# A change to a kernel

A Trainium2 kernel in raw Bass. Each change is traced through the code before it is run; then its result is given, and at the end why.

## The inputs

From the reference program:

~~~python
D_MODEL = 1024
BATCH = 1
SEQ = 256
DEPTH = 1
DEC_BATCH = 8
DEC_SEQ = 4
PAST_LEN = 1024
PAGE_SIZE = 128
MLA_HEADS = 8
MLA_NOPE = 64
MLA_ROPE = 32
MLA_V = 64
Q_LORA = 384
KV_LORA = 256
MLA_SCALE = (MLA_NOPE + MLA_ROPE) ** -0.5
DSA_HEADS = 8
DSA_KV_HEADS = 2
DSA_HEAD_DIM = 64
DSA_SCALE = DSA_HEAD_DIM ** -0.5
IDX_HEADS = 8
IDX_DIM = 64
IDX_ROPE = 32
IDX_TOPK_MAX = 256
IDX_W_SCALE = (IDX_HEADS * IDX_DIM) ** -0.5
REL_BUCKETS = 32
REL_MAX_DIST = 128
PEER_HEADS = 8
PEER_NKEYS = 128
PEER_EXPERTS = PEER_NKEYS * PEER_NKEYS
PEER_QDIM = 256
PEER_HALF = PEER_QDIM // 2
PEER_TOPK = 16
PEER_CHUNK = 256
ROPE_THETA = 10000.0
NORM_EPS = 1e-6
Q_BLOCK = 128
SPLITS = (Q_LORA, KV_LORA, MLA_ROPE, DSA_HEADS * DSA_HEAD_DIM, DSA_KV_HEADS * DSA_HEAD_DIM,
          DSA_KV_HEADS * DSA_HEAD_DIM, IDX_HEADS * IDX_DIM, IDX_DIM, IDX_HEADS)
D_IN = sum(SPLITS)
MIX_WIDTH = MLA_HEADS * MLA_V + DSA_HEADS * DSA_HEAD_DIM
kernel_name = 'hybrid_mla_dsa_peer_step'
~~~

The reference program's inputs, by name, type and shape:

~~~text
x_prompt: float32 [1, 256, 1024]
x_sample: float32 [8, 4, 1024]
cache_ckv: float32 [1, 80, 128, 256]
cache_krope: float32 [1, 80, 128, 32]
cache_k: float32 [1, 80, 128, 2, 64]
cache_v: float32 [1, 80, 128, 2, 64]
cache_kidx: float32 [1, 80, 128, 64]
page_table: int32 [8, 8]
rel_bias: float32 [32, 8]
g_attn: float32 [1, 1024]
w_in: float32 [1, 1024, 2024]
g_q: float32 [1, 384]
w_uq: float32 [1, 384, 768]
g_kv: float32 [1, 256]
w_uk: float32 [1, 256, 8, 64]
w_uv: float32 [1, 256, 8, 64]
w_out: float32 [1, 1024, 1024]
g_ffn: float32 [1, 1024]
w_pq: float32 [1, 1024, 2048]
peer_keys: float32 [1, 8, 2, 128, 128]
peer_u: float32 [1, 16384, 1024]
peer_v: float32 [1, 16384, 1024]
g_final: float32 [1024]
~~~

## The kernel

This version passes the check below. Parts that the changes do not touch are left out, as marked.

~~~python
import math
from contextlib import ExitStack
import numpy as np
import concourse.bass as bass
from concourse import mybir
F32 = mybir.dt.float32
U32 = mybir.dt.uint32
I32 = mybir.dt.int32
ALU = mybir.AluOpType
ACT = mybir.ActivationFunctionType
AX = mybir.AxisListType
DM, SEQ, NB, NT, PAST, PAGE = 1024, 256, 8, 4, 1024, 128
# ... lines 13 to 25 left out
KEYS, EXPERTS, PTOP = 128, 128 * 128, 16
P = [128, 128, NB * NT]
ROW0 = [0, 128, 256]
SPL = [QL, KVL, ROPE, NH * HD, KG * HD, KG * HD, NH * IDX, IDX, NH]
OFF = [sum(SPL[:i]) for i in range(len(SPL))]
O_CQ, O_CKV, O_KR, O_QB, O_KB, O_VB, O_QI, O_KI, O_WI = OFF
DIN = sum(SPL)
ZC = [512, 512, 512, DIN - 1536]
SK = PAST + NB * NT
UC = [(0, 512), (512, 512), (1024, NB * NT)]
NEG = -1e30
TAKEN = -3e38
GU = 1156
WD = 383
WS = 1031
FIRST_IN, HOT_IN, POST_IN, CONSTS_IN = 16 * 2, 16 * 2, 16 * 6, 16 * 13
NRING = 6
# ... lines 43 to 52 stand in the diff
CHOOSE, EARLY = 2, 18
PRELOADED = 4
SLOTS = [128, 128, 32]
BASE = [sum(SLOTS[:t]) for t in range(3)]
FRONT = 5 * W_IN + 4 * W_HEADS + 8 * W_PQ + 16 * CHOOSE
SHARES = [12 * CHOOSE, FRONT + 12 + 9 * W_PROMPT, FRONT + 3 * W_INDEX + 2 * STEPS * sum(W_MID.values())]
FIRST_SLOT = [0, EARLY, 128, 256]
def free(ap, *dims):
    return bass.AP(ap.tensor, ap.offset, [list(ap.ap[0])] + [list(d) for d in dims])
def build(nc, inp, cst, out, scr_b, scr_d, scr_s, scr_z1, scr_z2):
    ctx = ExitStack()
    with ctx:
        def sb(name, shape, dt=F32):
            return ctx.enter_context(nc.sbuf_tensor(name, shape, dt))
        def sem(name):
            return ctx.enter_context(nc.semaphore(name))
        ident = sb("ident", [128, 128])
# ... lines 70 to 92 left out
        x = [x_b[t % 2] for t in range(3)]
        xr = sb("xr", [128, PAIR, DM])
        eid = [sb(f"eid{t}", [128, SLOTS[t]], U32) for t in range(3)]
        gate = [sb(f"gate{t}", [128, SLOTS[t]]) for t in range(3)]
        ckv_nat = sb("ckv_nat", [128, 3, KVL])
        v_nat = sb("v_nat", [128, 3, 128])
        ckv_t = sb("ckv_t", [128, 2, 288])
        kk_t = sb("kk_t", [QKD, 288])
        kb_t = sb("kb_t", [128, 288])
        small = sb("small", [128, 128 + NB * NPG])
        page_sb = small[0:1, 128:128 + NB * NPG].bitcast(I32)
        rows = sb("rows", [128, RU + RV, DM])
        rows_f = rows[:, :, :].rearrange("p a b -> p (a b)")
        v_ring = [rows[:, i, :] for i in range(RV)]
        u_ring = [rows[:, RV + i, :] for i in range(RU)]
        spread = [sb(f"spread{i}", [128, PAIR, WIDE]) for i in range(RD)]
        dots = sb("dots", [128, RC])
        gelus = sb("gelus", [128, RC])
        wts = sb("wts", [128, RC])
        wflat = sb("wring", [128, NW * 8 * CW])
        wring = [wflat[:, i * 8 * CW:(i + 1) * 8 * CW].rearrange("p (k c) -> p k c", c=CW) for i in range(NW)]
        zflat = sb("z", [128, 2048])
        z = zflat[:, 0:DIN]
        xt_f = sb("xt", [128, 1024])
        xt = [xt_f[:, 0:8 * P[t]].rearrange("p (k n) -> p k n", k=8) for t in range(3)]
        mix_f = sb("mix_t", [128, 1024])
        xn2 = mix_f
        mix_t = [mix_f[:, 0:8 * P[t]].rearrange("p (k n) -> p k n", k=8) for t in range(3)]
        ql_f = sb("ql_t", [128, 2048])
        ql_t = ql_f[:, :].rearrange("p (c h n) -> p c h n", c=2, h=NH)
        qq_t = sb("qq_t", [QKD, NH, 128])
        qn_t = sb("qn_t", [128, HR, 128])
        qb_t = sb("qb_t", [128, HR, 128])
        cq_t = qn_t[:, 0:3, :]
        qp_t = [qb_t, qn_t]
        shared = sb("shared", [128, SHARED])
        used = [0]
        def carve(base, at, parts, *shape):
            n = int(np.prod(shape))
            a = base[0:parts, at:at + n]
            if len(shape) == 1:
# ... lines 134 to 153 left out
        o_t = zflat[:, :].rearrange("p (c h n) -> p c h n", c=2, h=NH)
        pages_f = [zflat[:, :], wflat[:, 0:2048], wflat[:, 2048:4096]]
# ... lines 156 to 159 left out
        nat_i = [carve(wflat, 2048 * i, 128, 4, NB * IDX) for i in range(2)]
# ... lines 161 to 174 left out
        ql_s = carve(ql_f, 0, 128, 2, NB, 32)
        i_s = carve(ql_f, 512, 32, SK)
        q_rope_s = carve(ql_f, 1568, 128, GRP, 128)
# ... lines 178 to 193 left out
        cand = ql_f[:, 0:512].rearrange("p (h c) -> p h c", h=2)
        hot = ql_f[:, 512:1024].rearrange("p (s c) -> p s c", c=16)
        lodge = [f.rearrange("p (k c) -> p k c", k=8) for f in
                 (rows_f[:, 0:4096], rows_f[:, 4096:8192], rows_f[:, 8192:12288], wflat[:, :])]
        LODGED = [[("in", 0), ("out", 0), ("pq", 2)], [("in", 1), ("out", 1), ("pq", 3)], [("in", 2), ("pq", 1)], [("in", 3)]]
        first_pq = [f[:, :].rearrange("p (k c) -> p k c", k=8) for f in (zflat, ql_f)]
# ... lines 200 to 206 left out
        hot_u = ql_f[0:32, 0:GU]
# ... lines 208 to 210 left out
        keys_nat = ql_f[:, :].rearrange("p (j d) -> p j d", j=16)
        acc = ctx.enter_context(nc.psum_tensor("acc", [128, DM], F32))
        banks = [ctx.enter_context(nc.psum_tensor(f"bank{i}", [128, 512], F32)) for i in range(NRING)]
        bank_full = [sem(f"bank{i}_full") for i in range(NRING)]
        bank_free = [sem(f"bank{i}_free") for i in range(NRING)]
# ... lines 216 to 223 left out
        def ready(eng, name):
            n = turn[name]
            eng.wait_ge(bank_full[n % NRING], n // NRING + 1)
            return banks[n % NRING]
# ... lines 228 to 232 left out
        class Signal:
            def __init__(self, name, steps, unit=1):
                self.sem, self.unit, self.sent = sem(name), unit, 0
                self.at = {k: i + 1 for i, k in enumerate(steps)}
            def send(self, ins, step):
                self.sent += 1
                assert self.at[step] == self.sent, (self.at, step)
                ins.then_inc(self.sem, self.unit)
            def wait(self, eng, step):
                eng.wait_ge(self.sem, self.at[step] * self.unit)
        tiles = [0, 1, 2]
        first_in = sem("first_consts_in")
        consts_in = sem("consts_in")
        hot_in, post_in, keys_in = sem("hot_in"), sem("post_consts_in"), sem("keys_in")
        lodge_in = [sem(f"lodge{i}_in") for i in range(4)]
        first_pq_in = sem("first_pq_in")
        z1_out, z2_out, z_in = sem("z1_stored"), sem("z2_stored"), sem("z_loaded")
# ... lines 250 to 256 stand in the diff
        idx_in = [sem(f"index_pages{b}_in") for b in range(2)]
        lat_in = [sem(f"latent_pages{i}_in") for i in range(3)]
        kv_in = [sem(f"kv_pages{i}_in") for i in range(3)]
        scr_d_out, scr_s_out, bias_in = sem("scratch_d_out"), sem("scratch_s_out"), sem("bias_in")
        bias_row_out = sem("bias_row_stored")
        stored_z = sem("stored_z")
        met = sem("met")
        xn_ready = Signal("xn_ready", tiles)
        cq_ready = Signal("cq_ready", tiles)
        post_ready = Signal("post_ready", tiles)
        qrope_ready = Signal("qrope_ready", tiles)
        HG = [NH * P[1] * (t + 1) // 512 for t in (0, 1)]
        probs_ready = Signal("probs_ready", [(k, t, g) for t in (0, 1) for k in "md" for g in range(HG[t])])
        STEPS_S = [(k, e) for k in "md" for e in range(STEPS)]
        GROUPS_S = [(k, g) for k in "md" for g in range(GRP)]
        logits_sb = Signal("logits_sb", list(probs_ready.at) + STEPS_S)
# ... lines 273 to 276 left out
        queries_ready = sem("sample_queries_ready")
        relu_used = Signal("relu_used", [(t, g) for t in (0, 1) for g in range(HG[t])])
        wexp_ready = Signal("wexp_ready", [0])
        sel_ready = Signal("sel_ready", tiles)
        w_even_used = Signal("w_even_used", [c for c in CHUNKS if c[2] % 2 == 0])
        xn2_ready = Signal("xn2_ready", tiles)
        ROOTS = [("x", 0), ("x", 1), ("x", 2), ("z", 0), ("h", 0), ("z", 1), ("h", 1), ("y", 0), ("z", 2), ("h", 2), ("y", 1),
                 ("y", 2)]
        square_ready = Signal("mean_square_ready", ROOTS)
        root_ready = Signal("root_ready", ROOTS)
        gate_sub = sem("gate_sub")
        gate_exp = sem("gate_exp")
        slots_ready = sem("slots_ready")
        chain_v, chain_a = sem("vector_chain"), sem("scalar_chain")
        links = {"v": 0, "a": 0}
        meetings = {}
        def link(eng, ins):
            k, s = {id(nc.vector): ("v", chain_v), id(nc.scalar): ("a", chain_a)}[id(eng)]
# ... lines 295 to 302 stand in the diff
            return lodge[i]
        def meet(eng):
            meetings[id(eng)] = meetings.get(id(eng), 0) + 1
            eng.drain().then_inc(met, 1)
            eng.wait_ge(met, 3 * meetings[id(eng)])
        u_in = [sem(f"u{i}_in") for i in range(RU)]
        v_in = [sem(f"v{i}_in") for i in range(RV)]
        dots_done, gelu_done = sem("dots_done"), sem("gelus_of_quads_done")
        spread_done, sums_done = sem("spread_weights_of_quads_done"), sem("sums_of_quads_done")
        acc_read = sem("acc_read")
        y_ready = Signal("y_ready", tiles)
        handovers = {}
        class Experts:
            def __init__(self, name, slot, lag):
                self.slot, self.lag, self.done, self.n = slot, lag, 0, 0
                self.log = handovers[name] = []
            def front(self, t):
                self.t, self.weight = t, 0
            def share(self, w):
                if self.t:
                    self.advance(w)
            def advance(self, w):
                self.weight += w
                self.log.append((self.t, w))
                assert self.weight <= SHARES[self.t], (self.t, self.weight)
                first, end = FIRST_SLOT[self.t:self.t + 2]
                until = first + (end - first) * self.weight // SHARES[self.t] - self.lag
                while self.n < until:
                    self.slot(max(self.t - 1, 0), self.n)
                    self.n += 1
            def rest(self, t):
                while self.n < BASE[t] + SLOTS[t]:
                    self.slot(t, self.n)
                    self.n += 1
# ... lines 337 to 345 left out
        def _(pe):
# ... lines 347 to 377 left out
                full(i, ("z", 2))
            def sum_slot(t, n):
                if n % PAIR < PAIR - 1:
                    return
                m, u = P[t], n // PAIR
                if u == BASE[t] // PAIR:
                    if t:
                        pe.wait_ge(acc_read, t)
                    for c in range(2):
                        mm(acc[0:m, c * 512:(c + 1) * 512], ident[0:m, 0:m], x[t][0:m, c * 512:(c + 1) * 512], True, False)
                pe.wait_ge(spread_done, u + 1)
                for j in range(PAIR):
                    v = u * PAIR + j
                    pe.wait_ge(v_in[v % RV], (v // RV + 1) * 16)
                for c in range(2):
                    for j in range(PAIR):
                        g, m = (WIDE * j, WIDE) if t < 2 else (0, 32)
# ... lines 395 to 401 stand in the diff
                    b = take(pe, (what, t, c))
                    src = xn_in[t] if what == "x" else xn2
                    for j in range(4):
                        k = 4 * c + j
                        i = tr(b[:, j * P[t]:(j + 1) * P[t]], src[0:P[t], k * 128:(k + 1) * 128])
# ... lines 407 to 414 stand in the diff
                b = take(pe, ("cq", t))
                for j in range(3):
                    i = tr(b[:, j * n:(j + 1) * n], cqn[0:n, j * 128:(j + 1) * 128])
                full(i, ("cq", t))
                post_ready.wait(pe, t)
                b = take(pe, ("kv", t))
                for j in range(2):
                    tr(b[:, j * 128:j * 128 + n], ckv_nat[0:n, t, j * 128:(j + 1) * 128])
                tr(b[0:QKD, 256:256 + n], kk[0:n, :])
                full(tr(b[:, 384:384 + n], z[0:n, O_KB:O_KB + 128]), ("kv", t))
                b = take(pe, ("qb", t))
                for r in range(HR):
                    i = tr(b[:, r * n:(r + 1) * n], qb_pairs[0:n, r * 128:(r + 1) * 128])
                full(i, ("qb", t))
                share(W_HEADS)
                read_done(pe, ("cq", t))
# ... lines 431 to 460 left out
            def values_up(t):
                n = P[t]
                b = take(pe, ("uv", t))
# ... lines 464 to 467 left out
                full(i, ("uv", t))
            def prompt(t):
# ... lines 470 to 539 left out
                read_done(pe, ("uv", t))
                read_done(pe, ("od", t, HG[t] - 1))
            def sample():
                r0 = ROW0[2]
                new = slice(r0, r0 + 32)
# ... lines 545 to 588 left out
                def logits(kind, e):
                    g, last = e // SUB, e % SUB == SUB - 1
# ... lines 591 to 594 left out
                    if kind == "m":
                        if last:
# ... lines 597 to 604 left out
                    else:
                        if last:
# ... lines 607 to 622 left out
                def attend(kind, e):
                    last = e % SUB == SUB - 1
# ... lines 625 to 627 left out
                    for p in range(2):
                        for q in range(GB):
                            i = mm(k[32 * q:32 * q + 32, 0:w], pt_s[e % 2][:, p * 128 + 32 * q:p * 128 + 32 * q + 32],
                                   nat[e % 3][:, q, p, :], p == 0, p == 1 and not last)
                    if last:
# ... lines 633 to 665 left out
                for kind in "md":
# ... lines 667 to 670 left out
                    for e in range(STEPS):
                        if e < STEPS - 1:
# ... lines 673 to 675 left out
                        if e < STEPS - 1:
# ... lines 677 to 685 left out
            def wo_product(c, t):
# ... lines 687 to 691 left out
                else:
                    for half in range(2):
                        key = (t, "out", 2 * c + half)
                        w = chunk_wait(key)
                        for k in range(8):
                            i = mm(b[0:P[t], CW * half:CW * half + CW], mix_t[t][:, k, 0:P[t]], w[:, k, :], k == 0, k == 7)
# ... lines 698 to 701 left out
            def query_product(c, t):
                n = P[t]
                b = take(pe, ("pq", c, t))
                for q in range(4):
# ... lines 706 to 708 left out
                    elif t == 0:
                        w, j = lodged(pe, "pq", c), q
                    else:
                        w, j = chunk_wait((t, "pq", 2 * c + q // 2)), q % 2
                    for k in range(8):
                        i = mm(b[:, q * n:(q + 1) * n], w[:, k, j * 128:(j + 1) * 128], xt[t][:, k, 0:n], k == 0, k == 7)
                    if t and q == 1:
                        w_even_used.send(i, (t, "pq", 2 * c))
                        share(W_PQ)
                full(i, ("pq", c, t))
                if t:
                    share(W_PQ)
                read_done(pe, ("pq", c, t))
# ... lines 722 to 738 left out
            for t in tiles:
                experts.front(t)
# ... lines 741 to 762 left out
                for c in range(4):
# ... lines 764 to 767 left out
                    elif c == 0:
                        z_product(1, 3)
                if t == 0:
                    for i in range(12):
                        experts.advance(CHOOSE)
                else:
                    experts.rest(t - 1)
            experts.rest(2)
        @block.scalar
        def _(act):
            def copy(name, o, i, last=True, scale=1.0):
                c = A.activation(o, i, ACT.Copy, scale=scale)
                if last:
# ... lines 781 to 787 left out
                    b = ready(act, ("uk", c))
                    copy(("uk", c), uk_t[:, :, c * 128:(c + 1) * 128], b[:, :].rearrange("p (a b) -> p a b", b=128))
            def bias_rows():
                for c in range(3):
                    w = min(512, GU - 512 * c)
                    b = ready(act, ("bias", c))
                    copy(("bias", c), bias_row[:, c * 512:c * 512 + w], b[0:NH, 0:w])
            def keep_z1(c):
                b = ready(act, ("z", c, 1))
                copy(("z", c, 1), z1_kept[:, c * 512:c * 512 + ZC[c]], b[:, 0:ZC[c]])
            def keep_z2():
                b = ready(act, ("z", 2))
                copy(("z", 2), z2_kept[:, :], b[:, :])
            def gelu_slot(t, n):
                if n % PAIR < PAIR - 1:
                    return
                u = n // PAIR
# ... lines 805 to 811 stand in the diff
                square_ready.wait(act, step)
                root_ready.send(A.activation(s, s, ACT.Sqrt), step)
            def split(a, m, n):
                return a.rearrange("p (a b) -> p a b", a=m)[:, :, 0:n]
            def x_evac(what, t):
                o = xt_in[t] if what == "x" else xt[t]
                for c in range(2):
                    b = ready(act, (what, t, c))
                    copy((what, t, c), o[:, 4 * c:4 * c + 4, :], split(b[:, 0:4 * P[t]], 4, P[t]))
            def heads_part(t):
                n, r0 = P[t], ROW0[t]
                b = ready(act, ("cq", t))
                copy(("cq", t), cq_t[:, :, 0:n], split(b[:, 0:3 * n], 3, n))
                b = ready(act, ("kv", t))
                copy(None, ckv_t[:, :, r0:r0 + n], split(b[:, 0:256], 2, n), False)
                copy(None, kk_t[:, r0:r0 + n], b[0:QKD, 256:256 + n], False)
# ... lines 828 to 843 left out
                for c in range(2):
# ... lines 845 to 847 left out
                    else:
                        for rows_, scale in ((slice(0, IDX), 1.0), (slice(IDX, QKD), MLA_SCALE)):
# ... lines 850 to 863 left out
            def prompt(t):
# ... lines 865 to 873 left out
                act.wait_ge(stored_z, 80 * (t + 1))
# ... lines 875 to 898 left out
                for n in range(2 * HG[t] + 1):
# ... lines 900 to 909 left out
                    if n == HG[t] + 1:
                        b = ready(act, ("uv", t))
                        copy(("uv", t), mix_t[t][:, 0:4, :], b[:, :].rearrange("p (a b) -> p a b", b=128))
                    share(W_PROMPT)
            def sample():
# ... lines 915 to 922 left out
                def evacuate(kind, e):
# ... lines 924 to 931 left out
                    else:
                        for half in range(2):
                            k = ready(act, ("pd", e, half))
                            if half == 0:
                                ready(act, ("ds", e - 2) if e > 1 else ("ms", STEPS - 1))
                            copy(("pd", e, half), kd_t[e % 2][:, 2 * half:2 * half + 2, :],
                                 k[:, :].rearrange("p (b k) -> p b k", b=2))
                def exps(kind, e):
# ... lines 940 to 944 left out
                    elif kind == "d":
                        ready(act, ("mspt", STEPS - 2 + e))
# ... lines 947 to 955 left out
                def outputs(kind, e):
                    k = ready(act, (kind + "spt", e))
                    last = e % SUB == SUB - 1
                    if last:
                        copy(None, pt_n[:, :], k[0:32, BLK:BLK + 128], False)
                    copy((kind + "spt", e), pt_s[e % 2][:, :], k[:, 0:BLK])
                def folded(kind, g):
                    k = ready(act, (kind + "fold", g))
                    for c in range(2):
                        qr = slice(16 * g, 16 * g + 16)
# ... lines 966 to 968 left out
                        else:
                            half = slice(c * 64, c * 64 + 64)
# ... lines 971 to 978 left out
                for kind in "md":
                    evacuate(kind, 0)
                    exps(kind, 0)
                    for e in range(STEPS):
                        if e == SUB:
                            factors(kind, 0)
                        if e < STEPS - 1:
# ... lines 986 to 988 left out
                        if e < STEPS - 1:
# ... lines 990 to 995 left out
                    if kind == "m":
                        k = ready(act, ("uv", 2))
                        copy(("uv", 2), mix_t[2][:, 0:4, :], split(k[:, 0:128], 4, 32))
# ... lines 999 to 1002 left out
            def queries(c, t):
                b = ready(act, ("pq", c, t))
                if c > 1:
                    ready(act, ("sc", c - 2, t))
                copy(("pq", c, t), qp_t[c % 2][:, :, 0:P[t]], split(b[:, 0:4 * P[t]], 4, P[t]))
# ... lines 1008 to 1017 left out
            for t in tiles:
                n = P[t]
                experts.front(t)
                if t:
                    meet(act)
                root(("z", t), slice(0, 2))
# ... lines 1024 to 1029 left out
                else:
                    act.wait_ge(stored_z, 80 * (t + 1))
# ... lines 1032 to 1041 left out
                if t:
# ... lines 1043 to 1052 left out
                    experts.rest(t - 1)
                    root(("y", t - 1))
                else:
# ... lines 1056 to 1060 left out
                    for c in range(1, 4):
                        experts.advance(CHOOSE)
                        experts.advance(CHOOSE)
                        gate_exps(t, c)
                        experts.advance(CHOOSE)
                        experts.advance(CHOOSE)
            experts.rest(2)
            root(("y", 2))
        @block.vector
        def _(dve):
            def spread_weights(t, u):
                k, j = u * PAIR % RC, u * PAIR - BASE[t]
                w = wts[:, k:k + PAIR]
                dve.wait_ge(gelu_done, u + 1)
                link(V, V.tensor_tensor(w, gelus[:, k:k + PAIR], gate[t][:, j:j + PAIR], ALU.mult))
                if u >= RD:
                    dve.wait_ge(sums_done, u - RD + 1)
                m, sel = (WIDE, sel64) if t < 2 else (32, sel32)
                V.tensor_tensor(spread[u % RD][:, :, 0:m], free(sel[:, 0:1], (0, PAIR), (1, m)),
                                free(w, (1, PAIR), (0, m)), ALU.mult).then_inc(spread_done, 1)
            def dot_slot(t, n):
                k, j = n % RC, n % PAIR if t < 2 else 0
# ... lines 1083 to 1092 stand in the diff
                    for q in range(128 // m):
                        i = V.tensor_copy(xr[m * q:m * q + m, j, :], xn2[m * j:m * j + m, :])
                link(V, i)
            experts = Experts("DVE", dot_slot, 0)
            share = experts.share
            def mean_square(src, width, col, junk):
                n = src.shape[0]
                a = small[0:n, col:col + 1]
                link(V, V.tensor_tensor_reduce(out=junk, in0=src, in1=src, scale=1.0, scalar=0.0, op0=ALU.mult,
                                               op1=ALU.add, accum_out=a))
                return V.tensor_scalar(a, a, 1.0 / width, EPS, ALU.mult, ALU.add)
            def norm(src, gain, o, col):
                a = small[0:src.shape[0], col:col + 1]
                return V.scalar_tensor_tensor(out=o, in0=src, scalar=a, in1=gain, op0=ALU.mult, op1=ALU.mult)
            def rms(src, gain, o, step, sig, t):
                square_ready.send(mean_square(src, DM, 4, o), step)
                root_ready.wait(dve, step)
# ... lines 1110 to 1113 left out
            def rope(t, src, heads, stride, o, o_stride):
                n = P[t]
                cc = free(ropet[0:n, t, 0:1], (0, heads), (1, 32))
                for half in range(2):
                    other = src.offset + 16 * (1 - half)
                    V.tensor_tensor(rope_b[0:n, 0:heads, 16 * half:16 * half + 16],
                                    bass.AP(src.tensor, other, [list(src.ap[0]), [stride, heads], [1, 16]]),
# ... lines 1121 to 1165 left out
            def prompt(t):
# ... lines 1167 to 1197 left out
                def logits(n, kind, g):
# ... lines 1199 to 1209 left out
                    logits_sb.send(V.tensor_reduce(out=small[:, 32 + c:32 + c + hp],
                                                   in_=s.rearrange("p (a b) -> p a b", a=hp), axis=AX.X, op=ALU.max,
# ... lines 1212 to 1226 left out
            def sample():
# ... lines 1228 to 1233 left out
                for g2 in range(KG):
                    q = slice(g2 * 64, g2 * 64 + 64)
# ... lines 1236 to 1246 left out
                    drained(V.tensor_scalar(relu_s[g], k[:, :], 0.0, wcol[:, g:g + 1], ALU.max, ALU.mult), ("is", b, g))
# ... lines 1248 to 1250 left out
                def greatest(kind, e):
                    w = BLK + 32 * (e % SUB == SUB - 1)
                    k = ready(dve, (kind + "s", e))
                    logits_sb.send(V.tensor_reduce(out=small[:, 32 + e:33 + e], in_=k[:, 0:w], axis=AX.X, op=ALU.max,
# ... lines 1255 to 1259 left out
                def shifts(kind, g):
# ... lines 1261 to 1263 left out
                    link(V, V.tensor_reduce(out=small[:, 72:73], in_=m, axis=AX.X, op=ALU.min))
                    shift_ready.send(V.tensor_scalar(small[:, 64 + at:64 + at + SUB], m, -1.0, small[:, 72:73], ALU.mult, ALU.add),
                                     (kind, g))
                def unite(kind, g):
# ... lines 1268 to 1272 left out
                    link(V, V.tensor_reduce(out=small[:, 73:74], in_=m, axis=AX.X, op=ALU.add))
# ... lines 1274 to 1303 left out
                def rounds():
                    for r in range(TOPK_S // 8 // STEPS):
                        link(V, V.max(small[0:32, 24:32], i_s))
                        link(V, V.match_replace(out=i_s, in_to_replace=small[0:32, 24:32], in_values=i_s, imm_value=TAKEN))
                for kind in "md":
                    greatest(kind, 0)
                    for e in range(STEPS):
# ... lines 1311 to 1313 left out
                        if e < STEPS - 1:
# ... lines 1315 to 1325 left out
            def top16(score, work, values, index, last=None):
# ... lines 1327 to 1330 left out
                for j in range(m):
                    V.max_index(index[j][:, 0:8], values[j][:, 0:8], score[j])
                    i = V.match_replace(out=work[j], in_to_replace=values[j][:, 0:8], in_values=score[j], imm_value=TAKEN)
                if last:
                    drained(i, last)
                    read_done(dve, last)
# ... lines 1337 to 1341 left out
                for j in range(m):
                    i = V.max_index(index[j][:, 8:16], values[j][:, 8:16], work[j])
                link(V, i)
            def choose(t, c, pause):
                n = P[t]
                hs = slice(2 * c, 2 * c + 2)
                ks = slice(32 * c, 32 * c + 32)
# ... lines 1349 to 1357 left out
                for half, (op, imm, e) in enumerate(((ALU.logical_shift_right, 4, ea), (ALU.bitwise_and, 15, eb))):
# ... lines 1359 to 1363 left out
                    link(V, V.tensor_reduce(out=e[0:n, ks], in_=hot[0:n, :, :], axis=AX.X, op=ALU.add))
# ... lines 1365 to 1368 left out
                spread_slots(t, c, eid[t], eu).then_inc(slots_ready, 1)
                pause()
                dve.wait_ge(gate_exp, 4 * t + c + 1)
                link(V, V.tensor_reduce(out=small[0:n, 96:98], in_=gt[0:n, hs, :], axis=AX.X, op=ALU.add))
# ... lines 1373 to 1377 left out
            def spread_slots(t, c, o, a):
                m, every = (WIDE, PAIR) if t < 2 else (32, 1)
# ... lines 1380 to 1384 left out
            def finish(t):
                n = P[t]
                dve.wait_ge(sums_done, (BASE[t] + SLOTS[t]) // PAIR)
# ... lines 1388 to 1393 left out
            for t in tiles:
                dve.wait_ge(x_in[t], 16)
                rms(x_in_sb[t][0:P[t], :], g_attn[0:P[t], :], xn_in[t], ("x", t), xn_ready, t)
            for t in tiles:
                n = P[t]
                experts.front(t)
# ... lines 1400 to 1422 left out
                for c in range(4):
# ... lines 1424 to 1431 left out
                    elif c:
                        choose(t, c, lambda: experts.advance(CHOOSE))
# ... lines 1434 to 1437 left out
                if t:
                    experts.rest(t - 1)
                    replicate(t)
                    finish(t - 1)
            experts.rest(2)
            finish(2)
            assert handovers["PE"] == handovers["Activation"] == handovers["DVE"]
            for t in (1, 2):
                assert sum(w for u, w in handovers["DVE"] if u == t) == SHARES[t], (t, sum(w for u, w in handovers["DVE"] if u == t))
        @block.gpsimd
        def _(pool):
            read_done(pool, ("bias", 2))
            nc.gpsimd.dma_start(scr_b, bias_row).then_inc(bias_row_out, 16)
            pool.wait_ge(bias_row_out, 16)
            nc.gpsimd.dma_start(scr_s.rearrange("(h t) c -> h t c", h=NH), bass.AP(scr_b.tensor, 0, [[GU, NH], [0, NT], [1, WS]])
                                ).then_inc(scr_s_out, 16)
            nc.gpsimd.dma_start(scr_d, bass.AP(scr_b.tensor, GU - 384, [[0, 128], [GU, NH], [1, WD]])).then_inc(scr_d_out, 16)
            pool.wait_ge(scr_s_out, 16)
            for h in range(NH):
                nc.gpsimd.dma_start(bias_s[h * NT:(h + 1) * NT, 0:PAST + NT],
                                    bass.AP(scr_s.tensor, h * NT * WS + NT - 1, [[WS - 1, NT], [1, PAST + NT]])
                                    ).then_inc(bias_in, 16)
            pool.wait_ge(scr_d_out, 16)
# ... lines 1461 to 1485 stand in the diff
                sp.dma_start(o, i).then_inc(s, 16)
            def bcast(src, n):
                return bass.AP(src.tensor, src.offset, [[0, 128], [1, n]])
            load(relb, inp["rel_bias"], hot_in)
            load(hot_u, cst["hot"], hot_in)
            sp.dma_start(x[0][:, :], inp["x_prompt"][0, 0:128, :]).then_inc(x_in[0], 16)
            load(g_attn[:, :], bcast(inp["g_attn"], DM), first_in)
            load(ident[:, :], cst["ident"], first_in)
            post_consts = [(ropet[:, 0:2, :], cst["rope"][0:256, :].rearrange("(a p) c -> p a c", p=128)),
                           (ropet[0:32, 2, :], cst["rope"][256:288, :]),
                           (g_q[:, :], bcast(inp["g_q"], QL)), (g_kv[:, :], bcast(inp["g_kv"], KVL)),
                           (uk_nat, inp["w_uk"][0].rearrange("(k p) h n -> p k (h n)", p=128)),
                           (w_uq[:, :, :], inp["w_uq"][0].rearrange("(k p) n -> p k n", p=128))]
            assert 16 * len(post_consts) == POST_IN
            consts = [(tri[:, :], cst["tri"]), (sel32[:, :], cst["sel"][:, 0:32]), (sel64[:, :], cst["sel"][:, 32:32 + WIDE]),
                      (iota16[:, :], cst["iota"]), (g_ffn[:, :], bcast(inp["g_ffn"], DM)),
                      (newmask[:, :, :], cst["newmask"]), (newmask_i[:, :], cst["newmask_i"]), (rep[:, :, :], cst["rep"]),
                      (rowsum[:, :, :], cst["rowsum"]), (fan[:, :], cst["fan"]), (ones[:, :], cst["ones"]),
                      (w_uv[:, :, :], inp["w_uv"][0].rearrange("(k p) h v -> p k (h v)", p=128)),
                      (g_fin[:, :], bcast(inp["g_final"], DM))]
            assert 16 * len(consts) == CONSTS_IN
            def weight_columns(o, w, cols, s):
                if w == "out":
                    half = NH * VD
                    load(o[:, 0:4, :], inp["w_out"][0, 0:half, cols].rearrange("(k p) n -> p k n", p=128), s)
                    for g2 in range(KG):
                        load(o[g2 * 64:g2 * 64 + 64, 4:8, :],
                             inp["w_out"][0, half + g2 * 256:half + (g2 + 1) * 256, cols]
                             .rearrange("(r d) n -> d r n", d=64), s)
                else:
                    load(o, inp["w_in" if w == "in" else "w_pq"][0, :, cols].rearrange("(k p) n -> p k n", p=128), s)
            def lodge_columns(w, c):
                i = [k for k in range(4) if (w, c) in LODGED[k]][0]
                wide = ZC[c] if w == "in" else 512
# ... lines 1520 to 1526 stand in the diff
                    w_even_used.wait(sp, CHUNKS[n])
                else:
                    ready(sp, ({"out": "wo", "pq": "pq"}[w], c // 2, t))
            page_of = []
# ... lines 1531 to 1538 stand in the diff
                                                     max_val=inp["cache_k"].shape[1] - 1))
            def store_rows(t):
                n, zt = P[t], z
                post_ready.wait(sp, t)
                for name, src in (("ckv", ckv_nat[0:n, t, :]), ("kr", kk[0:n, IDX:QKD]), ("k", zt[0:n, O_KB:O_KB + 128]),
                                  ("v", zt[0:n, O_VB:O_VB + 128]), ("ki", kk[0:n, 0:IDX])):
                    o = out[name + "_p"][t * 128:(t + 1) * 128, :] if t < 2 else out[name + "_s"]
                    sp.dma_start(o, src).then_inc(stored_z, 16)
            def page(table, pg, o, arrived):
                tb = table[0]
                if len(tb.shape) == 4:
                    tb = tb.rearrange("n p g d -> n p (g d)")
                sp.dma_start(o, tb[bass.ds(pg, 1), :, :].rearrange("a p c -> p (a c)")).then_inc(arrived, 16)
            def page_id(at):
                return sp.value_load(page_sb[0:1, at], min_val=0, max_val=inp["cache_k"].shape[1] - 1)
            def index_pages(k):
                for b in range(GB):
                    for p in range(4):
                        page(inp["cache_kidx"], page_of[b * NPG + 4 * k + p], nat_i[k][:, p, b * IDX:(b + 1) * IDX], idx_in[k])
                with sp.Fori(GB, NB) as b:
                    for p in range(4):
                        page(inp["cache_kidx"], page_id(bass.ds(b * NPG + 4 * k + p, 1)),
                             nat_i[k][:, p, bass.ds(b * IDX, IDX)], idx_in[k])
            def step_pages(kind, e):
                a, b = ((inp["cache_ckv"], nat_c[e % 3]), (inp["cache_krope"], nat_r[e % 3])) if kind == "m" else (
                    (inp["cache_k"], nat_k[e % 3]), (inp["cache_v"], nat_v[e % 3]))
# ... lines 1565 to 1570 left out
            def next_group(g):
                for i in range(GB * NPG):
                    page_of[i] = page_id(slice(g * GB * NPG + i, g * GB * NPG + i + 1))
# ... lines 1574 to 1579 left out
            load(x[1][:, :], inp["x_prompt"][0, 128:256, :], x_in[1])
            load(x_in_sb[2], inp["x_sample"].rearrange("b t d -> (b t) d"), x_in[2])
# ... lines 1582 to 1587 left out
            load(page_sb[:, :], inp["page_table"].rearrange("(o b) p -> o (b p)", o=1), page_ids_in)
            ready(sp, ("bias", 2))
            load(keys_nat, inp["peer_keys"][0].rearrange("h p k d -> k (h p) d"), keys_in)
# ... lines 1591 to 1595 left out
            lodge_columns("out", 0)
            ready(sp, ("z", 1, 1))
            lodge_columns("out", 1)
            ready(sp, ("uv", 0))
            sp.wait_ge(stored_z, 80)
            for i in range(2):
                weight_columns(first_pq[i], "pq", slice(256 * i, 256 * i + 256), first_pq_in)
            ready(sp, ("z", 2, 1))
            lodge_columns("pq", 1)
            ready(sp, ("wo", 0, 0))
            lodge_columns("pq", 2)
            ready(sp, ("wo", 1, 0))
            lodge_columns("pq", 3)
            read_done(sp, ("z", 3, 1))
            sp.dma_start(scr_z1, z1_kept).then_inc(z1_out, 16)
            chunks(1, "out", 0, 2)
            sp.wait_ge(z1_out, 16)
# ... lines 1613 to 1624 stand in the diff
            index_pages(1)
            output(0)
            load(x[2][0:P[2], :], inp["x_sample"].rearrange("b t d -> (b t) d"), x_in[2])
            store_rows(2)
            sp.wait_ge(stored_z, 240)
            sp.wait_ge(y_out, 16)
            ready(sp, ("kv", 2))
            qrope_ready.wait(sp, 2)
            step_pages("m", 0)
            for e in range(1, SUB):
                ready(sp, ("pi", e - 1, 3) if e < 3 else ("mso", 0))
                step_pages("m", e)
            next_group(1)
            for e in range(SUB, STEPS):
                ready(sp, ("mso", e - 3))
                step_pages("m", e)
            order = list(range(STEPS))
            for e in order:
                if e < 3:
                    ready(sp, ("mso", max(a for a in range(STEPS) if a % 3 == e)))
                else:
                    ready(sp, ("dso", e - 3))
                if e == 0:
                    next_group(0)
# ... lines 1649 to 1658 stand in the diff
            sp.wait_ge(y_out, 48)
            sp.wait_ge(stored_z, 240)
def shape_constants():
    f = np.float32
    pos = np.concatenate([np.arange(SEQ), np.tile(PAST + np.arange(NT), NB)]).astype(f)
    inv = (f(10000.0) ** (-np.arange(16, dtype=f) / f(16))).astype(f)
    ang = pos[:, None] * inv
    cos, sin = np.cos(ang).astype(f), np.sin(ang).astype(f)
    dist = np.maximum(PAST + NT - 1 - np.arange(GU), 0)
    nf = np.maximum(dist, 1).astype(f)
    large = 16 + (np.log(nf / f(16)) / f(math.log(8.0)) * f(16)).astype(np.int32)
    bucket = np.where(dist < 16, dist, np.minimum(large, REL_B - 1))
    col = np.arange(256)[None, :] - 128
    r = np.arange(32)
    b, t = r // NT, r % NT
    ht = np.arange(32) % NT
    s = np.arange(NB)
# ... lines 1676 to 1693 left out
INPUTS = ["x_prompt", "x_sample", "cache_ckv", "cache_krope", "cache_k", "cache_v", "cache_kidx", "page_table",
          "rel_bias", "g_attn", "w_in", "g_q", "w_uq", "g_kv", "w_uk", "w_uv", "w_out", "g_ffn", "w_pq", "peer_keys",
          "peer_u", "peer_v", "g_final"]
# ... lines 1697 to 1702 left out
def kernel(**inputs):
# ... lines 1704 to 1706 left out
    arrays, inp, cst, out = {}, {}, {}, {}
    for name in INPUTS:
        a = np.ascontiguousarray(inputs[name])
        arrays[f"in_{name}"] = a
        inp[name] = nc.dram_tensor(f"in_{name}", a.shape, mybir.dt.from_np(a.dtype), kind="ExternalInput").ap()
    inp["peer_u"], inp["peer_v"] = (inp[n].rearrange("l e d -> (l e) d") for n in ("peer_u", "peer_v"))
    for name, a in shape_constants().items():
        arrays[f"const_{name}"] = a
        cst[name] = nc.dram_tensor(f"const_{name}", a.shape, F32, kind="ExternalInput").ap()
# ... lines 1716 to 1722 left out
    build(nc, inp, cst, out, scr_b, scr_d, scr_s, scr_z1, scr_z2)
    r = run(nc, [arrays], core_ids=[0])
    return tuple(r.results[0][f"out_{n}"].reshape(s) for n, s in zip(OUTPUTS, SHAPES))
~~~

## The check

Each version is built for the chip and then run in the instruction-level simulator with its race detector on. The run must end, and the outputs must be finite and agree with the reference within bounds. A version can fail by a data race, a semaphore race, a deadlock, NaN or inf, wrong values, a read of memory that it has not written, or a refusal by the build. The simulator fills memory that was never written with NaN and refuses most reads of bytes that still belong to an earlier tile.

## Change 1, to the kernel above

~~~diff
--- before.py
+++ after.py
@@ -43,10 +43,11 @@
 SHARED = 4800
 NW = 2
 CW = 256
-RU, RV, RD = 5, 8, 2
+RU, RV, RD = 5, 8, 4
 PAIR = 2
 WIDE = 128 // PAIR
-RC = 4 * PAIR
+RC = 8 * PAIR
+GELU_LAG, SPREAD_LAG, SUM_LAG, V_LAG = 3, 3, 8, 5
 W_IN, W_PQ, W_HEADS, W_PROMPT, W_INDEX, W_MID = 1, 2, 4, 5, 4, {"m": 3, "d": 2}
 GB, GRP, BLK, SUB = 4, 2, 256, 4
 STEPS = GRP * SUB
@@ -250,7 +251,10 @@
         small_w_in = sem("small_w_in")
         x_in = [sem(f"x{t}_in") for t in tiles]
         y_out = sem("y_stored")
-        w_in_slot = [sem(f"w_slot{i}_in") for i in range(NW)]
+        w_in_slot = [sem(f"w_slot{i}_in") for i in range(4)]
+        wslots = [f.rearrange("p (k c) -> p k c", k=8) for f in (wflat[:, 0:2048], wflat[:, 2048:4096], zflat[:, :], ql_f[:, :])]
+        PLACES = {(1, "out"): (0, 1, 2, 3), (1, "pq"): (0, 1, 2, 0, 1, 2, 0, 1),
+                  (2, "out"): (1, 2, 0, 3), (2, "pq"): (1, 2, 0, 1, 2, 0, 1, 2)}
         CHUNKS = [(t, w, c) for t in (1, 2) for w, n in (("out", 4), ("pq", 8)) for c in range(n)]
         W_DMAS = {"in": 1, "out": 3, "pq": 1}
         page_ids_in = sem("page_ids_in")
@@ -295,8 +299,11 @@
             links[k] += 1
             ins.then_inc(s, 1)
             eng.wait_ge(s, links[k])
+        def place(n):
+            t, w, c = CHUNKS[n]
+            return PLACES[t, w][c]
         def chunk_count(n):
-            return 16 * sum(W_DMAS[CHUNKS[m][1]] for m in range(n % NW, n + 1, NW))
+            return 16 * sum(W_DMAS[CHUNKS[m][1]] for m in range(n + 1) if place(m) == place(n))
         def lodged(eng, w, c):
             i = [k for k in range(4) if (w, c) in LODGED[k]][0]
             eng.wait_ge(lodge_in[i], 16 * sum(W_DMAS[v] for v, _ in LODGED[i][:LODGED[i].index((w, c)) + 1]))
@@ -395,7 +402,7 @@
                         i = mm(acc[g:g + m, c * 512:c * 512 + 512], spread[u % RD][:, j, 0:m],
                                v_ring[(u * PAIR + j) % RV][:, c * 512:c * 512 + 512], False, False)
                 i.then_inc(sums_done, 1)
-            experts = Experts("PE", sum_slot, 2)
+            experts = Experts("PE", sum_slot, SUM_LAG)
             share = experts.share
             def transpose_x(t, what):
                 for c in range(2):
@@ -407,8 +414,8 @@
                     full(i, (what, t, c))
             def chunk_wait(key):
                 n = CHUNKS.index(key)
-                pe.wait_ge(w_in_slot[n % NW], chunk_count(n))
-                return wring[n % NW]
+                pe.wait_ge(w_in_slot[place(n)], chunk_count(n))
+                return wslots[place(n)]
             def heads_part(t):
                 n, r0 = P[t], ROW0[t]
                 cq_ready.wait(pe, t)
@@ -805,7 +812,7 @@
                 k = u * PAIR % RC
                 act.wait_ge(dots_done, n + 1)
                 A.activation(gelus[:, k:k + PAIR], dots[:, k:k + PAIR], ACT.Gelu).then_inc(gelu_done, 1)
-            experts = Experts("Activation", gelu_slot, 1)
+            experts = Experts("Activation", gelu_slot, GELU_LAG)
             share = experts.share
             def root(step, cols=slice(4, 5)):
                 s = small[0:P[step[1]], cols]
@@ -1083,10 +1090,12 @@
                 dve.wait_ge(u_in[n % RU], (n // RU + 1) * 16)
                 V.tensor_tensor_reduce(out=u_ring[n % RU], in0=u_ring[n % RU], in1=xr[:, j, :], scale=1.0, scalar=0.0,
                                        op0=ALU.mult, op1=ALU.add, accum_out=dots[:, k:k + 1]).then_inc(dots_done, 1)
-                if n == BASE[t] + SLOTS[t] - 1:
-                    spread_weights(t, n // PAIR)
-                elif n % PAIR == 0 and n > BASE[t]:
-                    spread_weights(t, n // PAIR - 1)
+                u, last = n // PAIR, n == BASE[t] + SLOTS[t] - 1
+                if n % PAIR == 0 and u - SPREAD_LAG >= BASE[t] // PAIR:
+                    spread_weights(t, u - SPREAD_LAG)
+                if last:
+                    for v in range(u - SPREAD_LAG + 1, u + 1):
+                        spread_weights(t, v)
             def replicate(t):
                 m = WIDE if t < 2 else 32
                 for j in range(PAIR if t < 2 else 1):
@@ -1461,25 +1470,32 @@
             pool.wait_ge(z2_out, 64)
             nc.gpsimd.dma_start(bias_d[:, :, :], bass.AP(scr_d.tensor, 127, [[NH * WD - 1, 128], [WD, NH], [1, 256]])
                                 ).then_inc(bias_in, 16)
+            def fetch_v(n):
+                t = [k for k in tiles if n >= BASE[k]][-1]
+                if n in (0, 4):
+                    ready(pool, ("pq", 2 + n // 4, 0))
+                if n >= RV:
+                    pool.wait_ge(sums_done, (n - RV) // PAIR + 1)
+                nc.gpsimd.indirect_dma_start(
+                    out=v_ring[n % RV], out_offset=None, in_=inp["peer_v"],
+                    in_offset=bass.IndirectOffsetOnAxis(ap=eid[t][:, n - BASE[t]:n - BASE[t] + 1], axis=0)
+                ).then_inc(v_in[n % RV], 16)
             for t in tiles:
                 for j in range(SLOTS[t]):
                     n = BASE[t] + j
                     if 4 * j % SLOTS[t] == 0:
                         pool.wait_ge(slots_ready, 4 * t + 4 * j // SLOTS[t] + 1)
                     if n == 0:
-                        ready(pool, ("pq", 1, 0))
+                        ready(pool, ("pq", 0, 0))
                     if n >= RU:
                         pool.wait_ge(dots_done, n - RU + 1)
                     nc.gpsimd.indirect_dma_start(
                         out=u_ring[n % RU], out_offset=None, in_=inp["peer_u"],
                         in_offset=bass.IndirectOffsetOnAxis(ap=eid[t][:, j:j + 1], axis=0)).then_inc(u_in[n % RU], 16)
-                    if n in (0, 4):
-                        ready(pool, ("pq", 2 + n // 4, 0))
-                    if n >= RV:
-                        pool.wait_ge(sums_done, (n - RV) // PAIR + 1)
-                    nc.gpsimd.indirect_dma_start(
-                        out=v_ring[n % RV], out_offset=None, in_=inp["peer_v"],
-                        in_offset=bass.IndirectOffsetOnAxis(ap=eid[t][:, j:j + 1], axis=0)).then_inc(v_in[n % RV], 16)
+                    if n >= V_LAG:
+                        fetch_v(n - V_LAG)
+            for n in range(BASE[2] + SLOTS[2] - V_LAG, BASE[2] + SLOTS[2]):
+                fetch_v(n)
         @block.sync
         def _(sp):
             def load(o, i, s):
@@ -1520,7 +1536,7 @@
                 weight_columns(lodge[i][:, :, 0:wide], w, slice(512 * c, 512 * c + wide), lodge_in[i])
             def chunk(n):
                 t, w, c = CHUNKS[n]
-                weight_columns(wring[n % NW], w, slice(c * CW, (c + 1) * CW), w_in_slot[n % NW])
+                weight_columns(wslots[place(n)], w, slice(c * CW, (c + 1) * CW), w_in_slot[place(n)])
             def chunk_used(n):
                 t, w, c = CHUNKS[n]
                 if c % 2 == 0:
@@ -1531,8 +1547,8 @@
             def chunks(t, w, first, last, ids=0):
                 for c in range(first, last):
                     n = CHUNKS.index((t, w, c))
-                    if n >= NW:
-                        chunk_used(n - NW)
+                    if w == "pq":
+                        chunk_used([m for m in range(n) if place(m) == place(n)][-1])
                     chunk(n)
                     for i in range(len(page_of), len(page_of) + ids):
                         page_of.append(sp.value_load(page_sb[0:1, i:i + 1], min_val=0,
@@ -1613,12 +1629,13 @@
             ready(sp, ("pq", 0, 0))
             sp.dma_start(z[:, :], scr_z1).then_inc(z_in, 16)
             store_rows(1)
+            ready(sp, ("uv", 1))
+            sp.wait_ge(stored_z, 160)
             chunks(1, "out", 2, 4)
             sp.wait_ge(page_ids_in, 16)
             chunks(1, "pq", 0, 8, PRELOADED)
-            ready(sp, ("uv", 1))
+            ready(sp, ("pq", 2, 1))
             sp.wait_ge(z2_out, 64)
-            sp.wait_ge(stored_z, 160)
             sp.dma_start(z[0:32, :], scr_z2).then_inc(z_in, 16)
             ready(sp, ("pq", 3, 1))
             index_pages(0)
@@ -1649,10 +1666,10 @@
                 if e == SUB:
                     next_group(1)
                 step_pages("d", e)
-            for c in (1, 0):
-                ready(sp, ("dso", max(a for a in range(STEPS) if a % 3 == c + 1)))
-                chunk(CHUNKS.index((2, "out", c)))
-            chunks(2, "out", 2, 4)
+            for c in range(3):
+                ready(sp, ("dso", STEPS - 3 + c))
+                chunks(2, "out", c, c + 1)
+            chunks(2, "out", 3, 4)
             chunks(2, "pq", 0, 8)
             output(1)
             output(2)
~~~

### Trace

1. Hunks in order.
 - Constants: RD 2 to 4, RC 8 to 16, and four new lags.
 - Weight slots: `w_in_slot` gets 4 semaphores. `wslots` covers two halves of `wflat`, plus `zflat` and `ql_f`, with placement by `PLACES`.
 - `place` and `chunk_count` index by slot.
 - PE lag 2 to 8. `chunk_wait` uses `wslots`.
 - Activation lag 1 to 3.
 - DVE spreads weights three pairs late.
 - Pool: `fetch_v` runs 5 slots behind the u fetches. The n == 0 wait changes from `("pq", 1, 0)` to `("pq", 0, 0)`.
 - SP: `chunk`, `chunks`, the order around tile 1, and the tail loop for tile 2.

2. Space. Each spread buffer is 2 × 64 × 4 = 512 bytes per partition, so two more add 1024. The three RC arrays grow by 8 × 4 × 3 = 96 bytes. Growth is small and the full total cannot be formed.

3. DVE spreads. Is every pair spread once?
 - Tile 0, n = 6: u = 3, 3 - 3 >= 0, so pair 0 is spread. At n = 126 pair 60 is spread. At n = 127 the loop takes 61, 62, 63.
 - Tile 1 starts at n = 128, u = 64; the first firing is n = 134 with pair 64.
 - Tile 2, n = 287, u = 143: pairs 141 to 143, after 140 at n = 286.
 No pair is missed or doubled.

4. Rings of 16. Dot n overwrites `dots` of n - 16. Before it, DVE has waited `gelu_done` for a pair about three pairs back, so that reader has finished. Gelu pair u overwrites `gelus` of pair u - 8 after `dots_done` n + 1, and DVE had by then linked the multiply of pair u - 4 or later. `spread[u % 4]` waits for `sums_done` u - 3. These close.

5. Could the lags deadlock?
 - At the last share of tile 1's front, DVE reaches slot 127 and spreads pair 63, which needs `sums_done` 60, that is, slots up to 119. PE's bound there is 128 - 8 = 120, so slot 119 is included exactly.
 - Slot 119 needs v(119), issued after u(124), which waits `dots_done` 120. That holds.
 - v(127) follows u(132), which waits `dots_done` 128, met by tile 0's last dot. u(128) also waits for `slots_ready` 5, sent by `choose(1, 0)` before the rest of tile 0.
 - Early part: slot 17 needs u(17), queued behind v(11), which needs `sums_done` 2. PE's twelve advances reach 18 - 8 = 10 slots, so pair 1 is summed.
 - Activation: a spread at slot n needs gelu slot n - 5, and its bound is lag 3.
 No cycle appears.

6. Weight slots.
 - (1, out) goes to 0, 1, 2, 3. Slots 2 and 3 are filled after `ready(sp, ("uv", 1))` and `stored_z` 160, so z's rows are stored and `o_t` has been consumed by the value product.
 - (1, pq) goes to 0, 1, 2, 0, 1, 2, 0, 1, each after `chunk_used` of the last chunk in that place. For pq 5 in slot 2 that is pq 2, an even chunk, with `w_even_used`.
 - z for tile 2 is reloaded after `("pq", 2, 1)`, the product reading chunks 4 and 5, so slot 2 is free.
 - Tile 2: dso 5 frees page buffer 5 % 3 = 2, slot 1; dso 6 frees `zflat`, slot 2; dso 7 frees slot 0. `PLACES` gives 1, 2, 0.
 - `chunk_count` sums DMAs over the same place, so the values match: out 0 then pq 0 in slot 0 gives 48, then 64.
 Some other uses of `ql_f` are in left-out lines; nothing printed contradicts the order.

7. `fetch_v`. It picks t from n, so `eid[t]` has the right column, and `slots_ready` for a larger u index was already waited on. v(0) still waits for `("pq", 2, 0)` and v(4) for `("pq", 3, 0)`: rows 0 to 3 are lodge 0, which holds pq 2, and rows 4 to 7 are lodge 1, which holds pq 3. Closed. The final loop fetches v(283) to v(287), so each v row is fetched once.

8. u at n == 0. What do the u rows hold? `u_ring = rows[:, RV + i, :]` begins at row 8. `lodge[2]` is `rows_f[:, 8192:12288]`, rows 8 to 11, and `LODGED` gives it `[("in", 2), ("pq", 1)]`. So u(0) to u(3) overwrite the weights that `query_product(1, 0)` reads through `lodged(pe, "pq", c)`. The old wait, `("pq", 1, 0)`, is fulfilled by the end of exactly that product. The new wait, `("pq", 0, 0)`, is fulfilled by the product before it, which reads `first_pq` in `zflat` and `ql_f`.

9. Does another wait order it? Pool also waits for `slots_ready` 1, sent by `choose(0, 0)`, which works on the scores of c = 0 alone. That shows pq 0 finished and its scores done. `query_product` ends with `read_done(pe, ("pq", c, t))`, and the scores of c plausibly follow it inside the same function; PE then takes c = 1. For n < 5 there is no `dots_done` wait. SP's load of pq 1 is ordered before PE's read only. Thus no printed line makes u(0) follow the matmuls of pq 1. The exact place of score 0 on PE is left out; only if pq 1 were issued before it would in-order matmul completion, as the Trainium skill's TensorE page states, close this.

10. The new wait also adds nothing to `slots_ready`, since scores of c = 0 already require pq 0 to be full. The indirect DMA into rows 8 to 11 therefore has no guard naming the reader of those rows. In time, PE may well read pq 1 while DVE still chooses, so values could come out right, but the two accesses remain unordered.

11. Weighing. The lags, rings and weight slots close on printed lines, subject to the left-out uses of `ql_f`. One access that the printed lines leave open is the u fetch over lodge 2 against PE's pq 1 read, on the first four slots. The likely outcome is a report from the race detector on `rows`, before any wrong value is compared. The doubt is PE's unseen order of scores and queries.

Verdict before the run: it fails with a data race (chance of passing: 21 in 100).

### Result

The version failed with a data race.

~~~text
RaceCondition: Single-core race (core 0)
WRITE(rows) without proper synchronization with prior op READ(rows) which is PE instruction #357, but this WRITE is only synchronized with PE instructions through #348. The current op is SDMA packets on SWDGE queue 0 (qPoolDynamic) engines 0,1,2,3,4,5,6,7,8,9,10,11,12,13,14,15 (#12 on engine 0).
Prior Instruction I-511 :  PE Matmult wait:S[lodge2_in]>=32 out=[dt.float32@bank5_set:[[512, 128], [1, 128]]] in=[dt.float32@xt_set:[[1024, 128], [1, 128]], dt.float32@rows_set+8192:[[13312, 128], [1, 128]]] start_tensor_calc=True stop_tensor_calc=False tile_size=(128, 128) tile_position=(0, 0) 
Current Instruction I-7222 :  PL DMACopy out=[dt.float32@rows_set+8192:[[13312, 128], [1, 1024]]] in=[dt.float32@in_peer_u_set:[[1024, 16384], [1, 1024]], dt.uint32@eid0_set:[[128, 128], [1, 1]], R[Pool_last_index_7220]] queue=qPoolDynamic mode=Copy oob_is_err=True cce_op=AluOpType.bypass single_packet=False ant_dge_precooked=False  update:S[u0_in]+=16
~~~

## Trying a fix

Steps 8 and 9 found this fault: the write at `rows_set+8192`, `update:S[u0_in]`, is u(0), and PE #357, waiting `S[lodge2_in]>=32`, reads pq 1. Pool's synchronization reaches only #348. The repair must restore `("pq", 1, 0)`, which names the reader finishing.

~~~diff
--- before.py
+++ after.py
@@ -1487,5 +1487,5 @@
                         pool.wait_ge(slots_ready, 4 * t + 4 * j // SLOTS[t] + 1)
                     if n == 0:
-                        ready(pool, ("pq", 0, 0))
+                        ready(pool, ("pq", 1, 0))
                     if n >= RU:
                         pool.wait_ge(dots_done, n - RU + 1)
~~~

The fullness of `("pq", 1, 0)` follows every matmul that reads lodge 2, and u(1) to u(3) are issued after the same Pool wait. Rows 0 to 7 keep their waits in `fetch_v`. The wait stood there in the passing version, so no new cycle is expected. The main risk is a second fault hidden behind the first: left-out users of `zflat` or `ql_f` under the new weight slots, or a lag too long. Chance of passing: 76 in 100.

The patched version passed the check.

The run confirms that waiting for `("pq", 1, 0)`, the last product to read rows 8 to 11, closes the race; the patched version was not run on a chip. The patch cures the fault and gives up only the earlier start of the `u` fetches. The lags and slots passed together, none tested alone.

## Why change 1 failed

The deciding rule comes from the code: a fill of reused rows has to be ordered after their last reader. Before the change, `ready(pool, ("pq", 1, 0))` did that for all of rows 8 to 11, as Pool issues the later fetches after it. The Trainium skill's DMA page says that DMA engines do not wait on semaphores; the issuing sequencer does. On a chip too none of Pool's waits would hold this fetch until PE had read pq 1, and PE could multiply by expert rows.

The trace in hindsight. The trace's verdict was right, and by the true cause: steps 8 and 9 decided it.

Step 5 is false in "a spread at slot n needs gelu slot n - 5" for the end of a tile. At n = 127 the new loop also spreads pair 63, which waits `gelu_done` 64, that is, gelu slot 127. Activation's front bound is 128 - 3 = 125, so that slot comes only in `experts.rest(0)`. The patched version keeps this and finished, so no deadlock followed in the simulator.

Step 9 leaned on left-out lines for `choose(0, 0)` and the scores; the message settles that their order does not cover the read. Step 10's timing remark was a guess. Step 6's doubt about `ql_f` is untouched by the patch, and the passing run reported no race there.

To carry over. When a change moves a wait earlier on a queue whose DMA fills reused memory, find every earlier tenant of those rows and check that the fill is still ordered after the last reader, by that wait or by another, and not merely after an earlier product on the same engine.
